# A change to a kernel

A Trainium2 kernel in Tile. Each change is traced through the code before it is run; then its result is given, and at the end why.

## The inputs

From the reference program:

~~~python
D_MODEL = 1024
BATCH = 1
SEQ = 256
DEPTH = 2
CHUNK = 64
N_META = 16
EPS = 1e-6
GLA_HEADS = 4
GLA_DV = D_MODEL // 2 // GLA_HEADS
GLA_DK = GLA_DV // 2
GLA_LOWRANK = 16
GLA_TAU = 16.0
FOX_DH = 64
FOX_HEADS = D_MODEL // 2 // FOX_DH
Q_BLOCK = 128
FORGET_BIAS_INIT = 4.0
D_FF = 128 * (-(-8 * D_MODEL // (3 * 128)))
CONV_W = 3
GLA_WIDTH = GLA_HEADS * GLA_DV
FOX_WIDTH = FOX_HEADS * FOX_DH
MIX_WIDTH = GLA_WIDTH + FOX_WIDTH
IN_SIZES = (GLA_HEADS * GLA_DK, GLA_HEADS * GLA_DK, GLA_WIDTH, GLA_WIDTH, GLA_LOWRANK,
            FOX_WIDTH, FOX_WIDTH, FOX_WIDTH, FOX_HEADS)
N_IN = sum(IN_SIZES)
DEPTH_2 = 1
ATTN_HEADS = 8
ATTN_KV_HEADS = 2
ATTN_HEAD_DIM = 64
Q_PER_KV = ATTN_HEADS // ATTN_KV_HEADS
WINDOW = 128
ATTN_BLOCK = WINDOW
ATTN_WIDTH = ATTN_HEADS * ATTN_HEAD_DIM
KV_WIDTH = ATTN_KV_HEADS * ATTN_HEAD_DIM
HGRN_HEADS = 4
HGRN_KEY_DIM = 128
HGRN_VAL_DIM = 128
HGRN_WIDTH = HGRN_HEADS * HGRN_VAL_DIM
HGRN_KEY_WIDTH = HGRN_HEADS * HGRN_KEY_DIM
def setup_inputs(seed=0):
    out = dict(first_inputs(seed))
    for name, value in second_inputs(seed + 1).items():
        if name != "x":
            out[name + "_2"] = value
    return out
def setup_inputs(seed=0):
    import zlib
    import numpy as np
    out = dict(_drawn_inputs(seed))
    spreads = {}
    factors = {'gla_norm': 2.797,
     'ln1_pre_2': 4.45,
     'ln1_post_2': 8.0,
     'ln2_post_2': 36.013,
     'attn_sinks_2': 21.648,
     'attn_out_norm_2': 5.398,
     'hgrn_lb_2': 8.0,
     'hgrn_out_norm_2': 8.0,
     'b_router_group_2': 3.673,
     'b_router_expert_2': 6.757}
    for name, (base, spread) in spreads.items():
        noise = np.random.default_rng([zlib.crc32(name.encode()), seed]).standard_normal(out[name].shape)
        drawn = base * np.exp(spread * noise) if base else spread * noise
        out[name] = __import__('jax').numpy.asarray(drawn.astype(out[name].dtype))
    for name, factor in factors.items():
        out[name] = (out[name] * factor).astype(out[name].dtype)
    return out
~~~

## The kernel

This version passes the check below. Parts that the changes do not touch are left out, as marked.

~~~python
from contextlib import ExitStack
import concourse.bass as bass
import concourse.tile as tile
from concourse import mybir
from concourse._compat import with_exitstack
F32 = mybir.dt.float32
F32R = mybir.dt.float32r
BF = mybir.dt.bfloat16
I32 = mybir.dt.int32
U32 = mybir.dt.uint32
AF = mybir.ActivationFunctionType
OP = mybir.AluOpType
AX = mybir.AxisListType
PSUM = bass.MemoryType.PSUM
NEG = -1e30
NT = 272
NM = 16
EPS = 1e-6
@with_exitstack
def kernel_body(ctx: ExitStack, tc: tile.TileContext, a: dict, out: bass.AP, dump=None):
    nc = tc.nc
    ctx.enter_context(tc.manual_schedule())
    pe, act, dve, pool, sp = nc.tensor, nc.scalar, nc.vector, nc.gpsimd, nc.sync
    def sb_pool(name, side="left", scope=ctx, **kw):
        return scope.enter_context(tc.tile_pool(name=name, bufs=1, side=side, **kw))
    const = sb_pool("const")
    state = sb_pool("state")
    small = sb_pool("small")
    ring = sb_pool("ring")
    ps_scope = ctx.enter_context(ExitStack())
    ps = ps_scope.enter_context(tc.tile_pool(name="ps", bufs=1, space=PSUM))
# ... lines 32 to 35 left out
    const1 = sb_pool("const1", "right", slots_scope)
    slots = sb_pool("slots", "right", slots_scope)
    def bank(tag, bufs, shape=(128, 512), dtype=F32):
        return ps.tile(list(shape), dtype, name=tag, tag=tag, bufs=bufs)
    def mm_bank(shape=(128, NT)):
        return bank("mm", 2, shape)
    def at_bank(shape=(128, 512)):
        return bank("at", 2, shape)
    def lg_bank(shape=(128, 512)):
        return bank("lg", 2, shape)
    def slot(tag, bufs, dtype=F32, n=NT, name=None):
        return slots.tile([128, n], dtype, name=name or tag, tag=tag, bufs=bufs)
    def sm(shape, name, bufs=2, dtype=F32):
        return small.tile(list(shape), dtype, name=name, tag=name, bufs=bufs)
    RING = 5
    def raw_tile(pl=ring, bufs=RING):
        return pl.tile([128, 2048], F32, name="raw", tag="raw", bufs=bufs)
    jp = const.tile([128, 128], F32)
    pool.iota(jp, pattern=[[1, 128]], base=0, channel_multiplier=-1, allow_small_or_imprecise_dtypes=True)
    xmeta = raw_tile()[:16, :1024]
    xtok = raw_tile().rearrange("p (i d) -> p i d", i=2)
    sp.dma_start(xmeta, a["meta_tokens"])
    for i in range(2):
        sp.dma_start(xtok[:, i], a["x"][0, i * 128:(i + 1) * 128, :])
    where = {}
    groups = [["attn_norm", "b_alpha"], ["ffn_norm", "gla_norm", "fox_norm", "final_norm", "c_2", "b_ada_2"],
              ["ln1_pre_2", "ln1_post_2", "ln2_pre_2", "ln2_post_2", "attn_out_norm_2", "hgrn_lb_2",
               "hgrn_out_norm_2"]]
    vrow, vcol, nrow = [], [], []
    for g, names in enumerate(groups):
        r = slots.tile([128, NT], F32, name="vrow", tag="tmp", bufs=8)
        n = 0
        for name in names:
            v = a[name].rearrange("(k p) -> k p", p=128) if len(a[name].shape) == 1 else \
                a[name].rearrange("l (k p) -> (l k) p", p=128)
            m = v.shape[0]
            (pool if g else act).dma_start(r[n:n + m, :128], v)
            where[name] = (g, n, m)
            n += m
        vrow.append(r), nrow.append(n)
        vcol.append(const.tile([128, n], F32, name="vcol%d" % g))
    w_au = const1.tile([16, 2, 256], F32)
    act.dma_start(w_au, a["w_alpha_up"].rearrange("l r c -> r l c"))
    bfor = const.tile([128, 2], F32)
    dve.memset(bfor, 0.0)
    for g in (32, 64, 96):
        act.dma_start(bfor[g:g + 8, :], a["b_forget"].rearrange("l h -> h l"))
    W = {"q": [], "next": 0, "tiles": {}, "from": {}}
    def wsm_load(l, eng):
        wsm = slots.tile([128, 8, 128], F32, name="wsm", tag="wsm", bufs=1)
        (pool if l else dve).memset(wsm, 0.0)
        wl = a["w_in"][l].rearrange("(k p) m -> p k m", p=128)
        eng.dma_start(wsm[:, :, 0:16], wl[:, :, 1536:1552])
        eng.dma_start(wsm[:, :, 32:40], wl[:, :, 3088:3096])
        W["tiles"][l, "sm"] = wsm
    def wsm_copy(l):
        wsm = W["tiles"][l, "sm"]
        for g in (64, 96):
            dve.tensor_copy(wsm[:, :, g:g + 8], wsm[:, :, 32:40])
    wsm_load(0, sp)
    ident = const.tile([128, 128], F32)
    dve.tensor_scalar(ident, jp, 0.0, None, op0=OP.is_equal)
    invd = const.tile([128, 1], F32)
    dve.memset(invd, 1.0 / 1024)
    nhalf = const.tile([128, 16], F32)
    dve.memset(nhalf, -0.5)
    def to_cols(g):
        pt = at_bank((128, 128))
        n = nrow[g]
        pe.transpose(pt[:, 0:n], vrow[g][:n, :128], ident[:n, :n])
        act.activation(vcol[g], pt[:, :n], AF.Copy)
    def cols(name):
        g, r0, n = where[name]
        return vcol[g][:, r0:r0 + n]
    def col(name, i):
        return cols(name)[:, i:i + 1]
    def stream_add(key, shape, ap):
        W["q"].append((key, shape, ap))
    def stream_load(pl):
        if W["next"] == len(W["q"]):
            return
        key, shape, ap = W["q"][W["next"]]
        if callable(ap):
            ap = ap()
        t = raw_tile(*pl)
        n = 1
        for s in shape:
            n *= s
        v = t[:, :n]
        if len(shape) == 2:
            v = v.rearrange("p (k m) -> p k m", k=shape[0])
        sp.dma_start(v, ap)
        W["tiles"][key] = v
        W["from"][key] = pl
        W["next"] += 1
    def stream_done(key):
        del W["tiles"][key]
        stream_load(W["from"].pop(key))
    def add_cols(key, w, c0, n=256):
        stream_add(key, (w.shape[0] // 128, n), w[:, c0:c0 + n].rearrange("(k p) m -> p k m", p=128))
    P = {"seq": [], "next": 0, "out": {}, "half": [], "used": 0, "pool": 4, "cap": 1 << 30}
    LA, SPLITS = 3, 4
    def piece_add(key, half):
        P["seq"].append((key, half))
    def piece_high(limit):
        while P["next"] < min(len(P["seq"]), limit, P["cap"]):
            i = P["next"]
            key, half = P["seq"][i]
            if key[1] == "q":
                m = key[2]
                srcs = [(slice(64 * j, 64 * j + 64), W["tiles"][2, "i", j][:, :, m * 64:(m + 1) * 64])
                        for j in range(2)]
                kk = 8
            elif key[1] == "o":
                kk, v = 8, W["tiles"][key]
                v = v[:, 4 - 4 * half:8 - 4 * half] if key[0] < 2 else v[:, half]
                srcs = [(slice(0, 128), v.rearrange("p a (b c) -> p (a b) c", c=128) if key[0] < 2 else
                         v.rearrange("p (a b) -> p a b", a=8))]
            else:
                v = W["tiles"][key]
                kk = v.shape[1]
                srcs = [(slice(0, 128), v[:, :, half * 128:(half + 1) * 128])]
            wh = split.tile([128, 8, 128], F32R, name="wh", tag="wh", bufs=SPLITS)[:, :kk]
            for sl, src in srcs:
                act.activation(wh[:, :, sl], src, AF.Copy)
            P["half"].append((i, key, half, kk, srcs, wh))
            P["next"] += 1
    def piece_low():
        for i, key, half, kk, srcs, wh in P["half"]:
            wl = split.tile([128, 8, 128], F32R, name="wl", tag="wl", bufs=SPLITS)[:, :kk]
            eng = pool if i % P["pool"] == P["pool"] - 1 else dve
            for sl, src in srcs:
                eng.tensor_tensor(wl[:, :, sl], src, wh[:, :, sl].bitcast(F32), op=OP.subtract)
            P["out"][i] = (wh, wl)
            if key[1] == "q":
                if key[2] == 3:
                    stream_done((2, "i", 0)), stream_done((2, "i", 1))
            elif half == 1 and key[1] != "sm":
                stream_done(key)
        P["half"].clear()
    def piece_take(ahead=LA):
        i = P["used"]
        P["used"] += 1
        piece_high(i + ahead if ahead < LA else i + 1 + LA)
        piece_low()
        return P["out"].pop(i)
    def piece_mm(po, piece, x, ks, tsl, first, last, off=0):
        wh, wl = piece
        n = len(ks)
        for j, k in enumerate(ks):
            xh, xl = x[k]
            f, e = first and j == 0, last and j == n - 1
            pe.matmul(po, wh[:, k - off], xh[:, tsl], start=f, stop=False)
            pe.matmul(po, wh[:, k - off], xl[:, tsl], start=False, stop=False)
            pe.matmul(po, wl[:, k - off], xh[:, tsl], start=False, stop=e)
    IN_TILES = [("fv0", 2576), ("fv1", 2832), ("fq0", 1552), ("fk0", 2064), ("fq1", 1808), ("fk1", 2320),
                ("gk", 256), ("gv0", 512), ("gv1", 768), ("gq", 0), ("gr0", 1024), ("gr1", 1280)]
    w_ada = a["w_ada_2"][0]
    def add_ada(g, k):
        stream_add(("ada", g, k), (2048,), w_ada[k * 128:(k + 1) * 128, g * 2048:(g + 1) * 2048])
    for l in range(2):
        piece_add((l, "sm"), 0)
        for n, c0 in IN_TILES:
            add_cols((l, n), a["w_in"][l], c0)
            piece_add((l, n), 0), piece_add((l, n), 1)
        for j in range(4):
            add_cols((l, "o", j), a["w_out"][l], j * 256)
        for j, half in ((0, 0), (1, 0), (0, 1), (1, 1), (2, 0), (2, 1), (3, 0), (3, 1)):
            piece_add((l, "o", j), half)
        for j in range(11):
            if j < 8:
# ... lines 207 to 209 left out
            for t in "ug":
                piece_add((l, t, j), 0), piece_add((l, t, j), 1)
        for j in range(4):
            for g, (k0, kn) in enumerate(((0, 8), (8, 8), (16, 6))):
                if l == 1 and j * 3 + g < 8:
                    add_ada(2, j * 3 + g)
                add_cols((l, "d", j, g), a["w_down"][l][k0 * 128:(k0 + kn) * 128], j * 256)
                piece_add((l, "d", j, g), 0), piece_add((l, "d", j, g), 1)
    w_in2, w_out2 = a["w_in_2"][0], a["w_out_2"][0]
    for j in (5, 6, 2, 0, 1, 3, 4, 7, 8, 9, 10):
        add_cols((2, "i", j), w_in2, j * 256)
        if j == 1:
            for m in range(4):
                piece_add((2, "q", m), 0)
        elif j != 0:
            piece_add((2, "i", j), 0), piece_add((2, "i", j), 1)
    for j in range(4):
        stream_add((2, "o", j), (2, 1024), w_out2[j * 256:(j + 1) * 256].rearrange("(k p) m -> p k m", p=128))
        piece_add((2, "o", j), 0), piece_add((2, "o", j), 1)
    FIXED, WIDE = 8, 12
    GROUPS = [(x, x + 1) for x in range(0, WIDE, 2)] + [tuple(range(x, x + 4)) for x in range(WIDE, 32, 4)]
    def expert_src(n, x):
        w = a["w_exp_%s_2" % n][0]
        if x < FIXED:
            return w[x].rearrange("(k p) m -> p k m", p=128)
        def src():
            e = nc.values_load(W["order"][0:1, x - FIXED:x - FIXED + 1], engines=[mybir.EngineType.SP], min_val=FIXED,
                               max_val=31)
            return w.rearrange("e (k p) m -> e p k m", p=128)[bass.ds(e, 1)].rearrange("e p k m -> (e p) k m")
        return src
    for group in GROUPS:
        for n in ("gate", "up", "down"):
            for x in group:
                stream_add((3, n, x), (8, 256) if n != "down" else (2, 1024), expert_src(n, x))
    R1 = (ring, RING)
    for _ in range(RING - 2):
        stream_load(R1)
    hT = state.tile([128, 8, NT], F32)
    def xslot(tag):
        return xp.tile([128, NT], F32R, name=tag, tag=tag, bufs=8)
    def split_x(src, g, n=NT):
        xh, xl = xslot("xh"), xslot("xl")
        act.activation(xh[:, :n], src, AF.Copy, scale=g)
        dve.scalar_tensor_tensor(xl[:, :n], src, g, xh[:, :n].bitcast(F32), op0=OP.mult, op1=OP.subtract)
        return xh, xl
    def sq_acc(acc, src, first):
        if first:
            act.activation(acc, src, AF.Square)
        else:
            sq = slot("tmp", 8)[:, :acc.shape[1]]
            act.activation(sq, src, AF.Square)
            dve.tensor_tensor(acc, acc, sq, op=OP.add)
    def rms_cols(acc, n):
        offs = [0, 128, n - 128] if n > 256 else [0, 128]
        m = len(offs)
        pm = at_bank((128, m))
        for i, o in enumerate(offs):
            pe.matmul(pm[:, i:i + 1], acc[:, o:o + 128], invd, start=True, stop=True)
        xx, r3 = sm((128, 3), "xx"), sm((128, 3), "r3")
        dve.tensor_scalar(xx[:, :m], pm, EPS, None, op0=OP.add)
        pool.tensor_tensor(r3[:, :m], xx[:, :m], nhalf[:, :m], op=OP.pow)
        return r3, offs
    def spread(r3, offs, n):
        pr = at_bank((128, n))
        for i, o in enumerate(offs):
            pe.transpose(pr[:, o:o + 128], r3[:, i:i + 1].to_broadcast([128, 128]), ident)
        rbc = sm((128, NT), "rbc")
        act.activation(rbc[:, :n], pr, AF.Copy)
        return rbc
    to_cols(0)
    acc = slot("acc", 2)
    xs = []
    def split_low(k):
        xh, xl, sq = xs[k]
        dve.scalar_tensor_tensor(xl, hT[:, k], col("attn_norm", k), xh.bitcast(F32), op0=OP.mult, op1=OP.subtract)
        if k:
            pool.tensor_tensor(acc, acc, sq, op=OP.add)
        xs[k] = (xh, xl)
    psm = at_bank((128, NT))
    ALL = slice(0, NT)
    for k in range(8):
        pt = bank(("mm", "lg")[k % 2], 2, (128, NT))
        pe.transpose(pt[:, 0:16], xmeta[:, k * 128:(k + 1) * 128], ident[:16, :16])
        for i in range(2):
            pe.transpose(pt[:, 16 + i * 128:144 + i * 128], xtok[:, i, k * 128:(k + 1) * 128], ident)
        xh, xl = xslot("xh"), xslot("xl")
        if k % 2:
            act.activation(hT[:, k], pt, AF.Copy)
        else:
            dve.tensor_copy(hT[:, k], pt)
        act.activation(xh, hT[:, k], AF.Copy, scale=col("attn_norm", k))
        sq = slot("tmp", 8) if k else acc
        act.activation(sq, hT[:, k], AF.Square)
        xs.append((xh, xl, sq))
        if k:
            split_low(k - 1)
        if k == 3:
            wsm_copy(0)
            first = piece_take(1)
        if k >= 4:
            piece_mm(psm, first, xs, (k - 4,), ALL, k == 4, False)
    split_low(7)
    piece_high(2)
    piece_low()
    piece_mm(psm, first, xs, range(4, 8), ALL, False, True)
    for _ in range(2):
        stream_load(R1)
    identb = const.tile([128, 128], BF)
    cmask = const1.tile([128, 128], BF)
    eqs = const1.tile([128, 4, 8], F32)
    nsel = const1.tile([128, 8, 128], BF)
    ones = const1.tile([128, NT], BF)
    reset = const1.tile([128, NT], BF)
    cb = const1.tile([128, NT], BF)
    ccol = const1.tile([128, 4, 88], F32)
    ccolf = ccol.rearrange("p a b -> p (a b)")
    hgla = const.tile([128, 8], F32)
    def conv_col(l, j, c):
        o = (l * 3 + j) * 44 + c
        return ccolf[:, o:o + 1]
    def conv_bias(l, c):
        o = 264 + l * 44 + c
        return ccolf[:, o:o + 1]
    modT = const.tile([128, 48], F32)
    gains = const.tile([128, 4, 8], F32)
    shp = const.tile([128, 8, 2, 2], F32R)
    lt = const.tile([128, 5, 4], F32)
    sink = const.tile([128, 2, 8], F32)
    hgain = const.tile([128, 4], F32)
    crep = const1.tile([128, 8, 32], F32)
    ada_ps = {}
    def late_setup():
        to_cols(1), to_cols(2)
        crow = slots.tile([88, 4, 128], F32, name="crow", tag="osq", bufs=1)
# ... lines 344 to 365 left out
        pt = at_bank((128, 4, 88))
# ... lines 367 to 389 left out
    def ada_step(g, k):
        if k == 0:
            ada_ps[g] = bank("o0", 1)
        w = W["tiles"][("ada", g, k)]
        for b in range(4):
            pe.matmul(ada_ps[g][32 * b:32 * b + 32, :], crep[:, k], w[:, b * 512:(b + 1) * 512],
                      start=k == 0, stop=k == 7, skip_group_check=True)
        stream_done(("ada", g, k))
        if k == 7:
            ada_ps[g, "m"] = slots.tile([128, 512], F32, name="mods", tag="osq", bufs=1)
            act.activation(ada_ps[g, "m"], ada_ps[g], AF.Copy)
    def ada_end(g):
        m = ada_ps[g, "m"]
        pt = at_bank((128, 4, 128))
        for s_ in range(4):
            pe.transpose(pt[:, s_], m[:, s_ * 128:(s_ + 1) * 128], ident)
        dve.tensor_tensor(modT[:, g * 16:(g + 1) * 16].rearrange("p (b s) -> p s b", b=4), pt[:, :, 0:128:32],
                          cols("b_ada_2")[:, g * 16:(g + 1) * 16].rearrange("p (b s) -> p s b", b=4), op=OP.add)
    def mod(i):
        return modT[:, i * 8:(i + 1) * 8]
    live = []
    later = {}
    now = [0]
    def at(d, fn, *args, first=False):
        q = later.setdefault(now[0] + d, [])
        q.insert(0 if first else len(q), (fn, args))
    def tick(fill=True):
        now[0] += 1
        if fill:
            piece_high(P["used"] + 1 + LA)
        for fn, args in later.pop(now[0], []):
            fn(*args)
        if fill:
            piece_low()
    def flush():
        while later:
            tick(False)
    def pump(n=1):
        for _ in range(n):
            for g in list(live):
                try:
                    next(g)
                except StopIteration:
                    live.remove(g)
    def token_major(tag, chunks):
        vt = slots.tile([128, 2, 512], F32, name=tag, tag=tag, bufs=1)
        vm = slots.tile([16, 512], F32, name=tag + "m", tag=tag + "m", bufs=1)
        for i in range(2):
            p = at_bank((128, 4, 128))
            for c in range(4):
                pe.transpose(p[:, c], chunks[c][:, 16 + i * 128:144 + i * 128], ident)
            pf = p.rearrange("p a b -> p (a b)")
            if i == 0:
                act.activation(vt[:, i], pf, AF.Copy)
            else:
                dve.tensor_copy(vt[:, i], pf)
        p = at_bank((16, 4, 128))
        for c in range(4):
            pe.transpose(p[:, c], chunks[c][:, 0:16], ident)
        act.activation(vm, p.rearrange("p a b -> p (a b)"), AF.Copy)
        return vt, vm
    live.append(late_setup())
    for l in range(2):
        T0 = 0 if l == 0 else 14
        qkv = {}
        mix = [None] * 8
        def fox_v():
            qkv["fvt"] = token_major("fvt", qkv["fv"])
            yield
        def fox():
            fvt, fvm = qkv["fvt"]
            o_t = [bank("o%d" % i, 1, (128, 8, 64)) for i in range(2)]
            den = [sm((128, 8), "den%d" % i, 1) for i in range(3)]
            obs = [None] * 3
            st = {}
            def logits(j, i):
                nk = 144 + 128 * i
                t0 = 16 + 128 * i
                for p in range(2):
                    h = 2 * j + p
                    lg = lg_bank((128, nk))
                    r = slice(64 * p, 64 * p + 64)
                    pe.matmul(lg, nsel[:, h, :], cb[:, 0:nk], start=True, stop=False)
                    pe.matmul(lg[:, t0:t0 + 128], identb, cmask, start=False, stop=False)
                    pe.matmul(lg, qkv["fq"][j][r, t0:t0 + 128], qkv["fk"][j][r, 0:nk], start=False, stop=True)
                    mx = sm((128, 1), "mx", 4)
                    dve.tensor_reduce(mx, lg, axis=AX.X, op=OP.max, negate=True)
                    e = slot("tmp", 8, name="e")
                    act.activation(e[:, :nk], lg, AF.Exp, bias=mx, accum_out=den[i][:, h:h + 1])
                    st[h, i] = e
            def turn(j, i):
                for p in range(2):
# ... lines 482 to 488 left out
                    pT = slots.tile([128, 384], F32, name="pT", tag="pT", bufs=3)
# ... lines 490 to 492 left out
            def pv(j, i):
                for p in range(2):
                    h = 2 * j + p
                    pT = st.pop((h, i))
                    hs = slice(h * 64, h * 64 + 64)
                    pe.matmul(o_t[i][:, h], pT[:16, 0:128], fvm[:, hs], start=True, stop=False)
                    for b in range(i + 1):
                        pe.matmul(o_t[i][:, h], pT[:, 128 + b * 128:256 + b * 128], fvt[:, b, hs],
                                  start=False, stop=b == i)
            def norm(i):
                n = 16 if i == 2 else 128
                o = o_t[i]
                sq = slots.tile([128, 512], F32, name="osq", tag="osq", bufs=1)
# ... lines 506 to 515 left out
            def norm2(i, n, o, f):
                obs[i] = slots.tile([128, 8, 64], F32, name="ob", tag="ob", bufs=3)
                dve.tensor_tensor(obs[i][:n], o, f[:n, 3, :, None].to_broadcast([n, 8, 64]), op=OP.mult)
# ... lines 519 to 537 left out
            def meta2(e):
                pt = at_bank((16, 8, 16))
                for h in range(8):
                    pe.transpose(pt[:, h], e[:, h], ident[:16, :16])
                pm = sm((16, 8, 16), "pm", 1)
                act.activation(pm, pt, AF.Copy)
                return pm
            def meta3(pm):
                o_t[2] = lg_bank((16, 8, 64))
                for h in range(8):
                    pe.matmul(o_t[2][:, h], pm[:, h], fvm[:, h * 64:h * 64 + 64], start=True, stop=True)
            todo = [(j, i) for j in range(4) for i in (0, 1)]
            nf = {}
            def meta():
                em = meta1()
                yield
                yield
                pm = meta2(em)
                yield
                meta3(pm)
                nf[2] = norm(2)
                yield
                yield
                yield
                norm2(2, *nf[2])
# ... lines 563 to 594 left out
        def gla_k():
# ... lines 596 to 612 left out
            kdm = slots.tile([16, 256], F32, name="kdm", tag="osqm", bufs=1)
# ... lines 614 to 625 left out
        def gla_s():
# ... lines 627 to 631 left out
            S = [slot("big", 44, name="S")[:, :256].rearrange("p (a b) -> p a b", a=2) for c in range(5)]
# ... lines 633 to 651 left out
        def gla_o():
# ... lines 653 to 656 left out
            for par in range(2):
# ... lines 658 to 667 left out
                sq = slots.tile([128, 512], F32, name="osq", tag="osq", bufs=1)
                sqm = slots.tile([16, 256], F32, name="osqm", tag="osqm", bufs=1)
                act.activation(sq, po.rearrange("p a b c -> p (a b c)"), AF.Square)
                act.activation(sqm, pm.rearrange("p a b -> p (a b)"), AF.Square)
                ob = slots.tile([128, 4, 128], F32, name="gob", tag="gob", bufs=2)
                obm = slots.tile([16, 2, 128], F32, name="gobm", tag="obm", bufs=2)
# ... lines 674 to 676 left out
                pool.memset(f[:, 0], 1.0)
                dve.tensor_reduce(f[:, 0, 0:4], sq.rearrange("p (a b) -> p a b", a=4), axis=AX.X, op=OP.add)
                dve.tensor_reduce(f[:16, 0, 4:6], sqm.rearrange("p (a b) -> p a b", a=2), axis=AX.X, op=OP.add)
                dve.tensor_scalar(f[:, 0], f[:, 0], 1.0 / 128, EPS, op0=OP.mult, op1=OP.add)
                pool.tensor_tensor(f[:, 1], f[:, 0], nhalf[:, :6], op=OP.pow)
# ... lines 682 to 684 left out
                dve.tensor_tensor(obm, obm, f[:16, 1, 4:6, None].to_broadcast([16, 2, 128]), op=OP.mult)
                obs.append((ob, obm))
            qkv["gob"] = obs
            yield
        def gla_out(c):
            ob, obm = qkv["gob"][c % 2]
            pt = at_bank((128, NT))
            pe.transpose(pt[:, 0:16], obm[:, c // 2], ident[:16, :16])
            for i in range(2):
                pe.transpose(pt[:, 16 + i * 128:144 + i * 128], ob[:, i * 2 + c // 2], ident)
            t = slot("tmp", 8)
            dve.scalar_tensor_tensor(t, pt, hgla[:, l * 4 + c:l * 4 + c + 1], qkv["gr"][c], op0=OP.mult, op1=OP.mult)
            mh, ml = slot("big", 44, F32R), slot("big", 44, F32R)
            act.activation(mh, t, AF.Copy)
            at(1, lambda: dve.tensor_tensor(ml, t, mh.bitcast(F32), op=OP.subtract))
            mix[c] = (mh, ml)
        if l:
            psm = at_bank((128, NT))
            piece_mm(psm, piece_take(), xs, range(8), ALL, True, True)
        r3, offs = rms_cols(acc, NT)
        pj = {}
        zz = slots.tile([128, 3, NT], F32, name="zz", tag="gvt", bufs=1)
        ez = slots.tile([128, 3, NT], F32, name="ez", tag="fvt", bufs=1)
        def log_gates():
            gates = slot("big", 44, name="gates")
            dve.tensor_tensor(gates, psm, pj["rbc"], op=OP.mult)
            yield
            act.activation(zz[:, 2], gates, AF.Identity, bias=bfor[:, l:l + 1])
            for p in range(2):
                pz = at_bank((128, NT))
                pe.matmul(pz, w_au[:, l, p * 128:(p + 1) * 128], gates[:16], start=True, stop=True)
                act.activation(zz[:, p], pz, AF.Identity, bias=col("b_alpha", l * 2 + p))
            act.activation(ez, zz, AF.Abs)
            yield
            act.activation(ez, ez, AF.Exp, scale=-1.0)
            yield
            act.activation(ez, ez, AF.Ln, bias=1.0)
            yield
            dve.scalar_tensor_tensor(zz, zz, 0.0, ez, op0=OP.min, op1=OP.subtract)
            yield
            cs = slot("big", 44, name="cs")
            dve.tensor_tensor_scan(cs, ones, zz[:, 2], 0.0, op0=OP.mult, op1=OP.add)
            Bc = [slot("big", 44, name="Bc") for _ in range(2)]
            for p in range(2):
                dve.tensor_tensor_scan(Bc[p], reset, zz[:, p], 0.0, op0=OP.mult, op1=OP.add)
            qkv["B"] = Bc
            yield
            p1 = slot("tmp", 8, BF, name="p1")
            dve.tensor_copy(p1, cs)
            dve.tensor_copy(cb[32:40], p1[32:40])
            dve.tensor_tensor(cs, cs, p1, op=OP.subtract)
            yield
            p2 = slot("tmp", 8, BF, name="p2")
            dve.tensor_copy(p2, cs)
            dve.tensor_copy(cb[64:72], p2[64:72])
            dve.tensor_tensor(cs, cs, p2, op=OP.subtract)
            dve.tensor_copy(cb[96:104], cs[96:104])
            yield
        def gr_out(t):
            th = slot("tmp", 8, name="th")
            act.activation(th, t, AF.Tanh, scale=0.5)
            at(1, gr_out2, t, th)
        def gr_out2(t, th):
            dve.scalar_tensor_tensor(t, th, 1.0, t, op0=OP.add, op1=OP.mult)
            qkv["grn"] = qkv.get("grn", 0) + 1
        def gla_outs():
            for c in range(4):
                while "gob" not in qkv or qkv.get("grn", 0) <= c:
                    yield
                gla_out(c)
                yield
        def in_out(n, po, t):
            if n[1] == "q":
                dve.scalar_tensor_tensor(t, po, 0.125, pj["rbc"], op0=OP.mult, op1=OP.mult)
            else:
                dve.tensor_tensor(t, po, pj["rbc"], op=OP.mult)
            if n[:2] == "gr":
                gr_out(t)
        u = 0
        for n, _ in IN_TILES:
            for half in range(2):
                tick()
                po = mm_bank() if u else lg_bank((128, NT))
                piece = piece_take()
                piece_mm(po, piece, xs, range(4), ALL, True, False)
                if u >= 9:
                    pump()
                piece_mm(po, piece, xs, range(4, 8), ALL, False, True)
                if u == 0:
                    pj["rbc"] = spread(r3, offs, NT)
                    live.append(log_gates())
                t = slot("big", 44, name="pj")
                at(1, in_out, n, po, t, first=True)
                qkv.setdefault(n[:2], []).append(t)
                pump()
                for m, g in (("fv1", fox_v), ("fk0", fox), ("gk", gla_k), ("gv1", gla_s), ("gq", gla_o)):
                    if (n, half) == (m, 1):
                        at(2, lambda g=g: live.append(g()))
                u += 1
        live.append(gla_outs())
        NN = NT - T0
        TT = slice(T0, NT)
        acc = slot("acc", 2)
        xn = [None] * 8
        def out_1(m, po):
            dve.tensor_tensor(hT[:, m, T0:], hT[:, m, T0:], po, op=OP.add)
            xh, xl = xslot("xh"), xslot("xl")
            g = col("ffn_norm", l * 8 + m)
            act.activation(xh[:, :NN], hT[:, m, T0:], AF.Copy, scale=g)
            sq = acc if m == 0 else slot("tmp", 8)
            act.activation(sq[:, :NN], hT[:, m, T0:], AF.Square)
            xn[m] = xh, xl
            at(1, out_2, m, xh, xl, g, sq)
        def out_2(m, xh, xl, g, sq):
            dve.scalar_tensor_tensor(xl[:, :NN], hT[:, m, T0:], g, xh[:, :NN].bitcast(F32), op0=OP.mult,
                                     op1=OP.subtract)
            if m:
                dve.tensor_tensor(acc[:, :NN], acc[:, :NN], sq[:, :NN], op=OP.add)
# ... lines 803 to 819 left out
        xs = xn
        D0 = 0 if l == 0 else 2
        NO = NN - D0
# ... lines 823 to 825 left out
        def conv_1(po, c, st):
            if c < 22 and c % 2 == 0:
                n = "fvt" if (c // 2) % 2 else "gvt"
                st["cv"] = slots.tile([128, 4, NT], F32, name="cv", tag=n, bufs=1)
            hs = slot("tmp", 8, name="hs")
            dve.tensor_tensor(hs[:, :NN], po, fl["rbc"][:, :NN], op=OP.mult)
            t = st["cv"][:, (c // 22) * 2 + c % 2, :NO]
            act.activation(t, hs[:, D0:NN], AF.Identity, bias=conv_bias(l, c), scale=conv_col(l, 2, c))
            st[c] = t
            at(1, conv_2, hs, t, c, st)
        def conv_2(hs, t, c, st):
            for j in (1, 0):
                s = 2 - j
                if D0:
                    o, i = t, hs[:, D0 - s:NN - s]
                else:
                    o, i = t[:, s:], hs[:, 0:NO - s]
                dve.scalar_tensor_tensor(o, i, conv_col(l, j, c), o, op0=OP.mult, op1=OP.add)
            if c >= 22:
                at(1, conv_3, t, c, st)
        def conv_3(t, c, st):
            act.activation(t, t, AF.Silu)
            at(1, conv_4, t, c, st)
        def conv_4(g, c, st):
            u = st.pop(c - 22)
            dve.tensor_tensor(u, u, g, op=OP.mult)
            mh, ml = slot("big", 44, F32R), slot("big", 44, F32R)
            act.activation(mh[:, :NO], u, AF.Copy)
            hid.append((mh, ml))
            at(1, lambda: dve.tensor_tensor(ml[:, :NO], u, mh[:, :NO].bitcast(F32), op=OP.subtract))
# ... lines 856 to 878 left out
        acc, acc2 = slot("acc", 2), None
        xs = []
# ... lines 881 to 889 left out
        def down_1(m, po):
# ... lines 891 to 905 left out
            at(1, down_2, m, xh, xl, g, n, src, sq)
        def down_2(m, xh, xl, g, n, src, sq):
            dve.scalar_tensor_tensor(xl[:, :n], src, g, xh[:, :n].bitcast(F32), op0=OP.mult, op1=OP.subtract)
            if m:
                for s_, ac in zip(sq, (acc, acc2)):
                    dve.tensor_tensor(ac[:, :NO], ac[:, :NO], s_[:, :NO], op=OP.add)
# ... lines 912 to 934 left out
    for n, ac in enumerate((acc, acc2)):
# ... lines 936 to 945 left out
    for _ in range(N2):
# ... lines 947 to 951 left out
    def c1(tag, bufs, shape=(256,), dtype=F32, pl=t2):
        return pl.tile([128] + list(shape), dtype, name=tag, tag=tag, bufs=bufs)
    def q4(name):
        return t2.tile([128, 4, 256], F32, name=name, tag="q4", bufs=6)
    xv = hT[:, :, 16:].rearrange("p k (i d) -> p i k d", i=2)
    wrg = keep.tile([128, 8, 64], F32, name="wrg")
    lrow = keep.tile([128, 64], F32, name="lrow")
    it = keep.tile([128, 2, 64], F32, name="it")
    before = keep.tile([128, 128], BF, name="before")
    onesb = keep.tile([128, 128], BF, name="onesb")
# ... lines 962 to 968 left out
    def w2k(name):
        return c1("w2k", 4, (512,), F32, t2l)
# ... lines 971 to 1006 left out
        dve.tensor_scalar(before, jp, 0.0, None, op0=OP.is_gt)
# ... lines 1008 to 1025 left out
        pt = at_bank((128, 64))
        for k in range(8):
            pe.matmul(pt, mod(3)[:, k:k + 1].to_broadcast([128, 128]), wr[:, k], start=k == 0, stop=k == 7)
        dve.tensor_tensor(lrow, pt, br, op=OP.add)
        dve.tensor_tensor(wrg, wr, gains[:, 2, :, None].to_broadcast([128, 8, 64]), op=OP.mult)
        yield
    H = {}
    def gates():
        F = H["F"]
        B, LF, EB, EMB = [q4(n) for n in ("hb", "lf", "eb", "emb")]
# ... lines 1036 to 1085 left out
    def head(h):
        ih = H.pop(("ih", h))
        pt = at_bank((128, 2, 128))
# ... lines 1089 to 1100 left out
        S = q4("S").rearrange("p a b -> p (a b)")[:, :896].rearrange("p (c b) -> p c b", c=7)
# ... lines 1102 to 1155 left out
        po = [bank("o%d" % i, 1, (128, 8, 64)) for i in range(2)]
# ... lines 1157 to 1190 left out
        def pv(i, j):
            pT = st.pop((i, j))
            for g in range(2):
                for b in range(i + 1):
                    pe.matmul(po[i][:, 4 * g + j], pT[:, g, b], sv[:, b, 64 * g:64 * g + 64], start=b == 0, stop=b == i)
# ... lines 1196 to 1230 left out
    def swa_out(c):
        pt = at_bank((128, 256))
        for i in range(2):
            pe.transpose(pt[:, i * 128:(i + 1) * 128], H["on"][i][:, c * 128:(c + 1) * 128], ident)
        if c < 1:
            mh, ml = [c1("mx", 2, (256,), F32R, t2l) for _ in range(2)]
        else:
            mh, ml = xslot("xh"), xslot("xl")
        g = col("attn_out_norm_2", c)
        act.activation(mh[:, A2], pt, AF.Copy, scale=g)
        dve.scalar_tensor_tensor(ml[:, A2], pt, g, mh[:, A2].bitcast(F32), op0=OP.mult, op1=OP.subtract)
        mix2[c] = (mh, ml)
    rb = {}
    def silu2(th, t, dst, kind, h):
        dve.scalar_tensor_tensor(dst, th[:, A2], 1.0, t[:, A2], op0=OP.add, op1=OP.mult)
        if kind == "h":
            dve.scalar_tensor_tensor(dst, dst, 0.5, H["EB"][:, h], op0=OP.mult, op1=OP.mult)
        H[kind, h, "done"] = 1
    def proj_out(kind, h, po):
# ... lines 1250 to 1255 left out
        if kind == "f":
            if "F" not in H:
                H["F"] = q4("f")
            F = H["F"][:, h]
# ... lines 1260 to 1286 left out
    def values(vT):
        pt = at_bank((128, 2, 128))
        for i in range(2):
            pe.transpose(pt[:, i], vT[:, i * 128:(i + 1) * 128], ident)
        H["sv"] = c1("sv", 1, (2, 128))
        act.activation(H["sv"], pt, AF.Copy)
# ... lines 1293 to 1299 left out
        po = (lg_bank if u < 2 else mm_bank)((128, 258))
# ... lines 1301 to 1308 left out
        at(1, proj_out, kind, h, po, first=u != 1)
# ... lines 1310 to 1315 left out
    def out_mm(k, i, piece):
        wh, wl = [w.rearrange("p (d a) b -> p d (a b)", d=2) for w in piece]
        mh, ml = mix2[k]
        ti = slice(i * 128, (i + 1) * 128)
        for x, w in ((mh, wh), (mh, wl), (ml, wh)):
            for d in range(2):
                pe.matmul(pm[i][d], x[:, ti], w[:, d], start=k == 0 and x is mh and w is wh,
                          stop=k == 7 and x is ml, skip_group_check=True)
# ... lines 1324 to 1344 left out
    for _ in range(N2B):
        stream_load((ring2b, N2B))
    ss = sm((128, 2, 8), "ss", 1)
    x3T = sb_pool("t2e", "right", t2l_scope).tile([128, 8, 256], F32, name="x3T")
    pl = [bank("o%d" % i, 1, (128, 64)) for i in range(2)]
    lgt = keep.tile([128, 2, 64], F32, name="lgt")
    tt = {}
    def post_1(i):
        for d in range(2):
            tt[i, d] = w2k("tt")
        for d in range(2):
            e = d if i else 1 - d
            sq = c1("sq", 2, (512,), F32, t2l)
            act.activation(sq, pm[i][d], AF.Square, accum_out=ss[:, i, d:d + 1])
            dve.tensor_tensor(tt[i, e], pm[i][e], arow[:, 4 * e:4 * e + 4].rearrange("p a b -> p (a b)"), op=OP.mult)
        dve.tensor_tensor(ss[:, i, 2:3], ss[:, i, 0:1], ss[:, i, 1:2], op=OP.add)
        dve.tensor_scalar(ss[:, i, 2:3], ss[:, i, 2:3], 1.0 / 1024, EPS, op0=OP.mult, op1=OP.add)
        pool.tensor_tensor(ss[:, i, 3:4], ss[:, i, 2:3], nhalf[:, :1], op=OP.pow)
    def post_2(i):
        for d in range(2):
            xd = xv[:, i, 4 * d:4 * d + 4]
            dve.scalar_tensor_tensor(xd, tt[i, d].rearrange("p (a b) -> p a b", a=4), ss[:, i, 3:4], xd, op0=OP.mult,
                                     op1=OP.add)
    def post_2b(i):
        for d in range(2):
            xd = xv[:, i, 4 * d:4 * d + 4]
            pt = at_bank((128, 4, 128))
            for c in range(4):
                pe.transpose(pt[:, c], xv[:, i, 4 * d + c], ident)
            act.activation(x3T[:, 4 * d:4 * d + 4, i * 128:(i + 1) * 128], pt, AF.Copy)
            sq = c1("sq", 2, (512,), F32, t2l)
            act.activation(sq.rearrange("p (a b) -> p a b", a=4), xd, AF.Square, accum_out=ss[:, i, 4 + d:5 + d])
    def post_3(i):
        dve.tensor_tensor(ss[:, i, 6:7], ss[:, i, 4:5], ss[:, i, 5:6], op=OP.add)
        dve.tensor_scalar(ss[:, i, 6:7], ss[:, i, 6:7], 1.0 / 1024, EPS, op0=OP.mult, op1=OP.add)
        pool.tensor_tensor(ss[:, i, 7:8], ss[:, i, 6:7], nhalf[:, :1], op=OP.pow)
        for k in range(8):
            for h in range(2):
                t = i * 128 + h * 64
                pe.matmul(pl[i][64 * h:64 * h + 64], x3T[:, k, t:t + 64], wrg[:, k], start=k == 0, stop=k == 7,
                          skip_group_check=True)
# ... lines 1386 to 1408 left out
    p3 = ctx.enter_context(tc.tile_pool(name="p3", bufs=1, space=PSUM))
    for _ in range(N3):
        stream_load((ring3, N3))
    def c3(tag, bufs, shape, dtype=F32):
        return t3.tile([128] + list(shape), dtype, name=tag, tag=tag, bufs=bufs)
    def b3(tag, bufs, shape=(512,)):
        return p3.tile([128] + list(shape), F32, name=tag, tag=tag, bufs=bufs)
# ... lines 1416 to 1422 left out
    def parts(i):
        h, z, f = [t[:, i].rearrange("p (a b) -> p a b", a=8) for t in (hh, hl, hf)]
        act.activation(h, xv[:, i], AF.Copy, scale=ss[:, i, 7:8])
        act.activation(f, xv[:, i], AF.Copy, scale=ss[:, i, 7:8])
        pool.tensor_tensor(z, f, h.bitcast(F32), op=OP.subtract)
# ... lines 1428 to 1447 left out
    PQ, XG, PT, WS, YG = {}, {}, {}, {}, {}
    BATCHES = [GROUPS[b:b + 2] for b in range(0, len(GROUPS), 2)]
    def xg_tile(b):
        return c3("xg%d" % (b % 2), 1, (8, 256))
    def onehots(b):
        n, m = sum(len(g) for g in BATCHES[b]), 128 // len(BATCHES[b][0])
        x0 = BATCHES[b][0][0]
        PQ[b] = c3("P", 2, (2, 256), F32R)
        ps_ = (pos if x0 < FIXED else posA)[:, :, x0:x0 + n]
        for i in range(2):
            dve.tensor_tensor(PQ[b][:, i, :n * m].rearrange("p (a b) -> p a b", a=n),
                              it[:, 1:2, 0:m].to_broadcast([128, n, m]), ps_[:, i, :, None].to_broadcast([128, n, m]),
                              op=OP.is_equal)
        XG[b] = xg_tile(b)
# ... lines 1462 to 1483 left out
        pt = b3("g", 1, (256 + 2 * n,))
# ... lines 1485 to 1499 left out
        for c0, n in ((0, "gate"), (256, "up")):
# ... lines 1501 to 1503 left out
                              W["tiles"][3, n, x][:, k], start=k == 0, stop=k == 7, skip_group_check=True)
# ... lines 1505 to 1512 left out
    def down_1(sg):
        pt = b3("dn", 2, (2, 128))
        for f in range(2):
            pe.transpose(pt[:, f], sg[:, f * 128:(f + 1) * 128], ident)
        hm = c3("hm", 1, (2, 128))
        dve.tensor_copy(hm, pt)
        return hm
# ... lines 1520 to 1527 left out
                    pe.matmul(pd[r], hm[:, f, r], W["tiles"][3, "down", x][:, f, d * 512:(d + 1) * 512], start=f == 0,
                              stop=f == 1, skip_group_check=True)
# ... lines 1530 to 1535 left out
    LAST = len(GROUPS) - 1
    def scatter(p):
        parts = YG.pop(p)
        for i in range(2):
            for n, part in enumerate(parts):
                for d in range(2):
                    pe.matmul(y[i][d], PT[p][:, i * 128:(i + 1) * 128], part[:, d * 512:(d + 1) * 512],
                              start=False, stop=p == LAST and n == 1, skip_group_check=True)
        del PT[p]
# ... lines 1545 to 1567 left out
    NV = 32 - FIXED
# ... lines 1569 to 1581 left out
    def over_both(o, hot, v):
        for j in range(2):
            dve.tensor_tensor(t4[:, j], hot[:, j], v[:, j, :, None].to_broadcast([128, 2, 32]), op=OP.mult)
        dve.tensor_tensor(o, t4[:, 0], t4[:, 1], op=OP.add)
    def two_parts(c, w):
        dve.tensor_copy(w2[:, :, c, 0], w[:, :, c])
        dve.tensor_tensor(w2[:, :, c, 1], w[:, :, c], w2[:, :, c, 0].bitcast(F32), op=OP.subtract)
# ... lines 1589 to 1593 left out
    cmp = [t3.tile([128, NV, NV], F32, name="cmp", tag=t, bufs=1) for t in ("yl", "yh")]
# ... lines 1595 to 1625 left out
    def most_over(mx):
        pt = b3("g", 1, (128,))
        pe.transpose(pt[0:1, :], mx, ident)
        dve.tensor_reduce(over[0:1], pt[0:1, :], axis=AX.X, op=OP.max)
    def dense():
        h2T = t3.tile([128, 8, 256], F32, name="h2T", tag="xg0", bufs=1)
        for k in range(8):
            z = t3.tile([128, 2, 128], F32, name="z", tag="sg", bufs=1)
# ... lines 1634 to 1645 left out
        with tc.For_i(0, 32, 1) as e:
# ... lines 1647 to 1649 left out
            for n, c0 in (("gate", 0), ("up", 256)):
                for f in range(2):
                    w = t3.tile([128, 4, 256], F32, name="wfb", tag=("yh", "yl")[f], bufs=1)
# ... lines 1653 to 1659 left out
            wd = [t3.tile([128, 1024], F32, name="wd%d" % f, tag=("yh", "yl")[f], bufs=1) for f in range(2)]
# ... lines 1661 to 1676 left out
    DENSE = 6
    for p in range(len(GROUPS)):
# ... lines 1679 to 1691 left out
        if p == LAST - 1:
            gbrow = t3.tile([128, 8, 128], F32, name="gbrow", tag="xg0", bufs=1)
# ... lines 1694 to 1709 left out
    fin = t3.tile([128, 4, 512], F32, name="fin", tag="xg1", bufs=1)
    for i in range(2):
        for d in range(2):
            act.activation(fin[:, d], y[i][d], AF.Square, accum_out=ss[:, i, d:d + 1])
            tt[i, d] = t3.tile([128, 512], F32, name="of", tag="P", bufs=2) if i == 0 else fin[:, 2 + d]
# ... lines 1715 to 1724 left out
_INS = ["x", "meta_tokens", "attn_norm", "w_in", "w_alpha_up", "b_alpha", "b_forget", "gla_norm", "fox_norm", "w_out",
# ... lines 1726 to 1729 left out
def kernel(**inputs):
# ... lines 1731 to 1735 left out
    for name in _INS:
        v = np.ascontiguousarray(inputs[name])
        arrays[f"in_{name}_dram"] = v
        aps[name] = nc.dram_tensor(f"in_{name}_dram", v.shape, mybir.dt.from_np(v.dtype), kind="ExternalInput").ap()
    out = nc.dram_tensor("out_0_dram", (1, 256, 1024), F32, kind="ExternalOutput").ap()
# ... lines 1741 to 1745 left out
~~~

## The check

Each version is built for the chip and then run in the instruction-level simulator with its race detector on. The run must end, and the outputs must be finite and agree with the reference within bounds. A version can fail by a data race, a semaphore race, a deadlock, NaN or inf, wrong values, a read of memory that it has not written, or a refusal by the build. The simulator fills memory that was never written with NaN and refuses most reads of bytes that still belong to an earlier tile. Tile gives a tile its slot at its first write; tiles of one tag take their slots in the order in which the code first writes them, while other ready work may be reordered; a deadlock over slots is found when the kernel is built. The race detector takes semaphore waits and drains, with what follows from them, as order. Queue order serves between TensorE's matmuls and transposes, except in the row-tile case below; on another engine it does not order a compute instruction's write after an earlier compute instruction's read, whatever the distance. It also counts as data races, when nothing orders them, two engines on one PSUM bank and 32-partition quadrant, reads included; two matmuls from different row tiles of one tiling mode into one bank and quadrant; and two Pool instructions in which different Q7 cores both read or both write the same 16 partitions, the cores being counted from each operand's start partition. A wait on an engine's compute instruction covers its earlier compute instructions. Most reads of SBUF or PSUM bytes last written under another tensor's name are refused, padding included.

## Change 1, to the kernel above

~~~diff
--- before.py
+++ after.py
@@ -54,9 +54,9 @@
     pool.iota(jp, pattern=[[1, 128]], base=0, channel_multiplier=-1, allow_small_or_imprecise_dtypes=True)
     xmeta = raw_tile()[:16, :1024]
     xtok = raw_tile().rearrange("p (i d) -> p i d", i=2)
-    sp.dma_start(xmeta, a["meta_tokens"])
     for i in range(2):
         sp.dma_start(xtok[:, i], a["x"][0, i * 128:(i + 1) * 128, :])
+    sp.dma_start(xmeta, a["meta_tokens"])
     where = {}
     groups = [["attn_norm", "b_alpha"], ["ffn_norm", "gla_norm", "fox_norm", "final_norm", "c_2", "b_ada_2"],
               ["ln1_pre_2", "ln1_post_2", "ln2_pre_2", "ln2_post_2", "attn_out_norm_2", "hgrn_lb_2",
@@ -80,6 +80,8 @@
     dve.memset(bfor, 0.0)
     for g in (32, 64, 96):
         act.dma_start(bfor[g:g + 8, :], a["b_forget"].rearrange("l h -> h l"))
+    ready = const.tile([128, 1], F32)
+    act.activation(ready, bfor[:, 0:1], AF.Copy)
     W = {"q": [], "next": 0, "tiles": {}, "from": {}}
     def wsm_load(l, eng):
         wsm = slots.tile([128, 8, 128], F32, name="wsm", tag="wsm", bufs=1)
@@ -92,7 +94,6 @@
         wsm = W["tiles"][l, "sm"]
         for g in (64, 96):
             dve.tensor_copy(wsm[:, :, g:g + 8], wsm[:, :, 32:40])
-    wsm_load(0, sp)
     ident = const.tile([128, 128], F32)
     dve.tensor_scalar(ident, jp, 0.0, None, op0=OP.is_equal)
     invd = const.tile([128, 1], F32)
@@ -124,7 +125,11 @@
         v = t[:, :n]
         if len(shape) == 2:
             v = v.rearrange("p (k m) -> p k m", k=shape[0])
-        sp.dma_start(v, ap)
+        if W["next"]:
+            sp.dma_start(v, ap)
+        else:
+            for h in (slice(0, 128), slice(128, 256)):
+                sp.dma_start(v[:, :, h], ap[:, :, h])
         W["tiles"][key] = v
         W["from"][key] = pl
         W["next"] += 1
@@ -194,10 +199,15 @@
     def add_ada(g, k):
         stream_add(("ada", g, k), (2048,), w_ada[k * 128:(k + 1) * 128, g * 2048:(g + 1) * 2048])
     for l in range(2):
-        piece_add((l, "sm"), 0)
-        for n, c0 in IN_TILES:
+        if l:
+            piece_add((l, "sm"), 0)
+        for i, (n, c0) in enumerate(IN_TILES):
             add_cols((l, n), a["w_in"][l], c0)
             piece_add((l, n), 0), piece_add((l, n), 1)
+            if l == 0 and i == 0:
+                add_after = len(P["seq"])
+        if l == 0:
+            P["seq"].insert(add_after + 1, ((l, "sm"), 0))
         for j in range(4):
             add_cols((l, "o", j), a["w_out"][l], j * 256)
         for j, half in ((0, 0), (1, 0), (0, 1), (1, 1), (2, 0), (2, 1), (3, 0), (3, 1)):
@@ -242,8 +252,11 @@
             for x in group:
                 stream_add((3, n, x), (8, 256) if n != "down" else (2, 1024), expert_src(n, x))
     R1 = (ring, RING)
-    for _ in range(RING - 2):
+    for i in range(RING - 2):
         stream_load(R1)
+        if i == 0:
+            wsm_load(0, sp)
+            wsm_copy(0)
     hT = state.tile([128, 8, NT], F32)
     def xslot(tag):
         return xp.tile([128, NT], F32R, name=tag, tag=tag, bufs=8)
@@ -278,42 +291,40 @@
         return rbc
     to_cols(0)
     acc = slot("acc", 2)
+    ALL = slice(0, NT)
     xs = []
     def split_low(k):
-        xh, xl, sq = xs[k]
+        xh, xl = xs[k]
         dve.scalar_tensor_tensor(xl, hT[:, k], col("attn_norm", k), xh.bitcast(F32), op0=OP.mult, op1=OP.subtract)
-        if k:
-            pool.tensor_tensor(acc, acc, sq, op=OP.add)
-        xs[k] = (xh, xl)
-    psm = at_bank((128, NT))
-    ALL = slice(0, NT)
     for k in range(8):
-        pt = bank(("mm", "lg")[k % 2], 2, (128, NT))
-        pe.transpose(pt[:, 0:16], xmeta[:, k * 128:(k + 1) * 128], ident[:16, :16])
+        pt = bank(("mm", "lg", "at")[k % 3], 2, (128, NT))
         for i in range(2):
             pe.transpose(pt[:, 16 + i * 128:144 + i * 128], xtok[:, i, k * 128:(k + 1) * 128], ident)
+        pe.transpose(pt[:, 0:16], xmeta[:, k * 128:(k + 1) * 128], ident[:16, :16])
         xh, xl = xslot("xh"), xslot("xl")
         if k % 2:
             act.activation(hT[:, k], pt, AF.Copy)
         else:
             dve.tensor_copy(hT[:, k], pt)
         act.activation(xh, hT[:, k], AF.Copy, scale=col("attn_norm", k))
-        sq = slot("tmp", 8) if k else acc
-        act.activation(sq, hT[:, k], AF.Square)
-        xs.append((xh, xl, sq))
+        xs.append((xh, xl))
         if k:
             split_low(k - 1)
         if k == 3:
-            wsm_copy(0)
-            first = piece_take(1)
-        if k >= 4:
-            piece_mm(psm, first, xs, (k - 4,), ALL, k == 4, False)
+            piece_high(1)
+        if k == 5:
+            piece_low()
     split_low(7)
     piece_high(2)
     piece_low()
-    piece_mm(psm, first, xs, range(4, 8), ALL, False, True)
     for _ in range(2):
         stream_load(R1)
+    for g in range(2):
+        sq = slots.tile([128, 4, NT], F32, name="sq", tag=("fvt", "gvt")[g], bufs=1)
+        act.activation(sq, hT[:, 4 * g:4 * g + 4], AF.Square)
+        ac = slot("tmp", 8) if g else acc
+        dve.tensor_reduce(ac, sq.rearrange("p k t -> p t k"), axis=AX.X, op=OP.add)
+    dve.tensor_tensor(acc, acc, ac, op=OP.add)
     identb = const.tile([128, 128], BF)
     cmask = const1.tile([128, 128], BF)
     eqs = const1.tile([128, 4, 8], F32)
@@ -467,6 +478,7 @@
                 t0 = 16 + 128 * i
                 for p in range(2):
                     h = 2 * j + p
+                    assert "cb" in qkv
                     lg = lg_bank((128, nk))
                     r = slice(64 * p, 64 * p + 64)
                     pe.matmul(lg, nsel[:, h, :], cb[:, 0:nk], start=True, stop=False)
@@ -698,11 +710,13 @@
             act.activation(mh, t, AF.Copy)
             at(1, lambda: dve.tensor_tensor(ml, t, mh.bitcast(F32), op=OP.subtract))
             mix[c] = (mh, ml)
+        pj = {}
+        def narrow():
+            ps_ = at_bank((128, NT))
+            piece_mm(ps_, piece_take(), xs, range(8), ALL, True, True)
+            return (ps_,) + rms_cols(acc, NT)
         if l:
-            psm = at_bank((128, NT))
-            piece_mm(psm, piece_take(), xs, range(8), ALL, True, True)
-        r3, offs = rms_cols(acc, NT)
-        pj = {}
+            psm, r3, offs = narrow()
         zz = slots.tile([128, 3, NT], F32, name="zz", tag="gvt", bufs=1)
         ez = slots.tile([128, 3, NT], F32, name="ez", tag="fvt", bufs=1)
         def log_gates():
@@ -739,6 +753,7 @@
             dve.tensor_copy(cb[64:72], p2[64:72])
             dve.tensor_tensor(cs, cs, p2, op=OP.subtract)
             dve.tensor_copy(cb[96:104], cs[96:104])
+            qkv["cb"] = 1
             yield
         def gr_out(t):
             th = slot("tmp", 8, name="th")
@@ -770,11 +785,13 @@
                 if u >= 9:
                     pump()
                 piece_mm(po, piece, xs, range(4, 8), ALL, False, True)
-                if u == 0:
+                if u == (0 if l else 2):
+                    if l == 0:
+                        psm, r3, offs = narrow()
                     pj["rbc"] = spread(r3, offs, NT)
                     live.append(log_gates())
                 t = slot("big", 44, name="pj")
-                at(1, in_out, n, po, t, first=True)
+                at(1 if l else max(1, 3 - u), in_out, n, po, t, first=l or u > 2)
                 qkv.setdefault(n[:2], []).append(t)
                 pump()
                 for m, g in (("fv1", fox_v), ("fk0", fox), ("gk", gla_k), ("gv1", gla_s), ("gq", gla_o)):
~~~

### Trace

1. The hunks in order.
- The `xmeta` load moves behind the two `xtok` loads on `sp`.
- `ready` [128,1] joins `const`, and `act` copies `bfor[:, 0:1]` into it.
- `wsm_load(0, sp)` moves to after the first stream load, followed at once by `wsm_copy(0)`.
- The first stream load splits into two column halves.
- Piece `(0,"sm")` moves from the head of `P["seq"]` to index `add_after + 1`.
- The transpose loop rotates over the tags mm, lg and at. It no longer forms `sq`, `acc` or `psm`.
- New squares `sq` [128,4,NT] use tags `fvt` and `gvt`, with two reduces into `acc` and `ac`.
- `logits` gains `assert "cb" in qkv`, and `log_gates` sets that key.
- `narrow()` forms `psm` and `rms_cols`. Layer 0 calls it at u = 2, and `log_gates` starts there instead of at u = 0.
- The `in_out` delay becomes `max(1, 3 - u)` for layer 0.

2. Are the moved loads complete before use? `xmeta` is read by `pe.transpose(pt[:, 0:16], xmeta...)`, now the last transpose of each k, and a DMA-to-TensorE dependency is tracked by tile. The split load has `ap` of 8 by 256 per partition. Slices 0:128 and 128:256 cover all of `v`. `wsm` gets its memset, two DMAs, then `wsm_copy` of columns 32:40 to 64 and 96. All bytes are written before `piece_high` reads them. `ready` reads a column that the memset wrote on all 128 partitions. These close.

3. Does the piece order match the takes? For l = 0, i = 0, `add_after` is 2, so the insert is at index 3: fv0.0, fv0.1, fv1.0, sm, fv1.1. Takes at u = 0, 1, 2 are indices 0, 1, 2, then `narrow()` takes index 3, and u = 3 takes index 4. They match. With `LA, SPLITS = 3, 4`, the take at i = 3 calls `piece_high(7)`, leaving 3, 4, 5, 6 in flight, four tiles. Piece 2's last matmul is already written by then. The tile `fv1` is freed only at `half == 1`, index 4. This closes.

4. Transpose-loop banks. k = 0, 3, 6 take mm; 1, 4, 7 lg; 2, 5 at. Each is read by one copy into `hT[:, k]`. Two buffers per tag suffice. `xs` holds (xh, xl), and `split_low` unpacks two. The new squares read all of `hT`, which is written by k = 7. The reduce of `p t k` along X gives NT sums, in F32 and in SBUF. `ac` from g = 1 is added into `acc`. Legal.

5. PSUM for u = 0..2. u = 0 takes lg; u = 1 and u = 2 take the two mm banks. With `now` = u + 1, the `in_out` calls land on 1+3, 2+2 and 3+1, all tick 4. That tick runs at the start of u = 3, before u = 3 takes mm. Since `first` is false for them, their order is 0, 1, 2. This closes.

6. `narrow()` uses `ps_` and `pm` of tag at, then `spread` takes `pr`. `pm` is freed by the read into `xx`, so `pr` can use its slot while `ps_` waits for `gates`. `late_setup` is partly left out, so whether it holds an at bank across a yield is not shown.

7. When do the steps of `log_gates` now fall? It is appended at u = 2 before that unit's `pump()`. One pump per unit below u = 9 gives:
- u = 2: `gates`.
- u = 3: `zz`, then `act.activation(ez, zz, AF.Abs)`.
- u = 4: Exp.
- u = 5: Ln.
- u = 6: `dve.scalar_tensor_tensor(zz, zz, 0.0, ez, ...)`.
- u = 7: the scans.
- u = 8: the first `cb` part.
- u = 9, first pump: the second part and `qkv["cb"] = 1`.

8. Does the assert hold? `fk0` half 1 is u = 7, `now` = 8, so `fox` joins at tick 10, u = 9. `log_gates` stands earlier in `live`, so its eighth step runs first in that pump. The assert holds.

9. Do the other users of tags `gvt` and `fvt` still come after `zz` and `ez`? `ez = slots.tile(..., tag="fvt", bufs=1)` has its last access in the u = 6 instruction. The next tile of tag `fvt` is `vt` in `token_major("fvt", ...)`, called by `fox_v`. `fv1` half 1 is u = 3, `now` = 4, and `at(2, ...)` gives tick 6, the start of u = 5. The pump of u = 5 therefore runs Ln of `log_gates` and then `fox_v`, one unit before `ez` is read for the last time. Before the change `log_gates` began at u = 0, so that read was at u = 4, ahead of `fox_v`. In layer 1 it still is.

10. What do the engines hold? At u = 5 `token_major` writes `act.activation(vt[:, i], pf, AF.Copy)` for i = 0 and `dve.tensor_copy(vt[:, i], pf)` for i = 1. `vt` shares the one `fvt` slot, so both need `ez` released. That release depends on all of `ez`'s accessors, including the DVE instruction of u = 6. On the DVE queue `dve.tensor_copy(vt[:, 1], pf)` is written ahead of it. The Trainium skill's PSUM page states that VectorE's queue is strict FIFO. The kernel enters `tc.manual_schedule()`, so the written order is read as the queue order. The copy waits for the release, and the release waits for an instruction behind the copy. Could a reorder save it? Other ready work could pass the blocked copy only if the scheduler were free to move it; under the manual schedule that is doubtful.

11. Does tag `gvt` share the fault? `zz` ends at the u = 7 scans, and `gv1` half 1 is u = 15, so `gla_s` comes much later. The new `sq` tiles of both tags are read by their reduces before `zz` and `ez` are first written. Closed.

12. The fault met first is the slot cycle on `fvt` in layer 0, between `vt` and `ez`, which the build's slot check should report. The at-bank doubt in step 6 is unshown and ranks below it. The residual chance of a pass rests on the scheduler moving the u = 6 DVE instruction ahead of the blocked copy. The forecast is a deadlock.

Verdict before the run: it deadlocks (chance of passing: 14 in 100).

### Result

The version deadlocked.

~~~text
DeadlockException: Deadlock detected!
Tile fvt_556 (needed by I-563, InstActivation from kernel.py::454) is waiting for a slot of tag 'fvt' (without tag= or offset=, a tile's tag is its name) of pool 'slots' (bufs=1); all of that tag's slots are held by ez_256.
Tile at_570 (needed by I-571, InstMatmult from kernel.py::459) is waiting for a slot of tag 'at' (without tag= or offset=, a tile's tag is its name) of pool 'ps' (bufs=2); all of that tag's slots are held by at_558, at_564.
Tile raw_581 (needed by I-582, InstDMACopy from kernel.py::129) is waiting for a slot of tag 'raw' (without tag= or offset=, a tile's tag is its name) of pool 'ring' (bufs=5); all of that tag's slots are held by raw_227, raw_229, raw_312, raw_374, raw_485.
If the tiles on a line above must be live at the same time, raise bufs= for their tag or give some of them another tag.
  line 1758, in kernel: with tile.TileContext(nc) as tc:
~~~

## Trying a fix

Steps 9 and 10 found it: `fvt_556`, first written by I-563, is `vt`, and `ez_256` is `ez`, whose last reader is written one unit later. The at and raw lines follow from that stall. Layer 0's `fox_v` must start one unit later, keeping the late `log_gates`.

~~~diff
--- before.py
+++ after.py
@@ -797,5 +797,5 @@
                 for m, g in (("fv1", fox_v), ("fk0", fox), ("gk", gla_k), ("gv1", gla_s), ("gq", gla_o)):
                     if (n, half) == (m, 1):
-                        at(2, lambda g=g: live.append(g()))
+                        at(3 if l == 0 and m == "fv1" else 2, lambda g=g: live.append(g()))
                 u += 1
         live.append(gla_outs())
~~~

`fox_v` now joins at tick 7, so it runs in the pump of u = 6, after `log_gates` in `live`. The last read of `ez` is then written before both `vt` copies. `fox` joins at tick 10, still after `qkv["fvt"]` exists, and layer 1 keeps its timing. The at banks turn over within `token_major`. The remaining risk is a later fault that the stopped build hid, perhaps in the left-out steps of `late_setup`. Chance of passing: 82 in 100.

The patched version passed the check.

The pass confirms that the order of `ez` and `vt` was the only fault the check met, and that the `at` and `raw` waits were its consequences; the patched version was not run on a chip. The patch cures the fault. It gives up one unit of `fox_v`'s lead over `fox` in layer 0. Pairing `fox_v` with `fq0` in the list of starts would, by the same count, also put it after the last read of `ez`, moving both layers; that was not run.

## Why change 1 failed

The rule, from the statement of the check and step 10: tiles of one tag take slots in written order, and a slot is freed only after every accessor of its tile. A deadlock follows where no other slot of the tag can come free and an access of the slot's old tile is itself held, directly or through other waits, behind an instruction that needs the new tile; here that access is the last read of `ez`. Before the change, `log_gates` began at u = 0, so that read stood ahead of `fox_v`.

On a chip. The build stops while the instructions are being ordered, so no program exists and nothing reaches a chip.

The trace in hindsight. Step 9 decided it, with step 10 closing the cycle. Step 11 is false in "`gv1` half 1 is u = 15": `gv1` is the ninth entry of `IN_TILES`, so its half 1 is u = 17; the conclusion stands, though it also rested on `gla_s`, which is partly left out. Step 10's doubt whether a reorder could save the copy is settled: it did not. Step 6's doubt about `at` banks rested on left-out lines of `late_setup`; the patched version keeps `narrow()` and passes, so that was no separate fault.

To carry over. When a generator is started later in a pumped schedule, recount the unit of its last access to each tile against the unit where the tile that needs its slot is first written; here two units of delay moved that access from u = 4 to u = 6, past `fox_v` at u = 5.
